# Reworked tail of the FFN output: final RMS norm, last accumulation order and output stores

A Trainium2 kernel in raw Bass, reviewed for correctness before it was run.

## The reference

~~~python
import math
import jax, jax.numpy as jnp
from jax import lax
import numpy as np
D_MODEL = 2048
BATCH = 1
SEQ = 256
DEPTH = 1
SB_HEADS = 4
SB_HEAD_DIM = 256
SB_WIDTH = SB_HEADS * SB_HEAD_DIM
Q_BLOCK = 128
K_BLOCK = 128
GM_GROUPS = 4
GM_CHUNK = 128
GM_WIDTH = 512
GM_GROUP_DIM = GM_WIDTH // GM_GROUPS
S5_WIDTH = 512
S5_GROUP_DIM = 16
S5_GROUPS = S5_WIDTH // S5_GROUP_DIM
S5_STATE = 64
S5_DT_MIN = 1e-3
S5_DT_MAX = 1e-1
N_BRANCH = 3
MEM_LEN = 256
X_HEADS = 4
X_HEAD_DIM = 128
X_WIDTH = X_HEADS * X_HEAD_DIM
FFN_HIDDEN = ((8 * D_MODEL + 3 * 256 - 1) // (3 * 256)) * 256
RMS_EPS = 1e-6
OFF_Q = SB_WIDTH
OFF_K = OFF_Q + SB_WIDTH
OFF_V = OFF_K + SB_WIDTH
OFF_GM = OFF_V + 2 * GM_WIDTH
OFF_S5 = OFF_GM + S5_WIDTH
N_IN = OFF_S5 + N_BRANCH * D_MODEL
kernel_name = "hybrid_sb_gmlp_s5_gated_block"
def rms_norm(x, gain):
    xf = x.astype(jnp.float32)
    y = xf * lax.rsqrt(jnp.mean(xf * xf, axis=-1, keepdims=True) + RMS_EPS)
    return (y * gain.astype(jnp.float32)).astype(x.dtype)
def stick_breaking_attention(q, k, v):
    b, h, s, dh = q.shape
    nb = s // Q_BLOCK
    scale = dh ** -0.5
    kb_idx = jnp.arange(K_BLOCK)
    u_strict = (kb_idx[:, None] > kb_idx[None, :]).astype(jnp.float32)
    outs = []
    for i in range(nb):
        klen = (i + 1) * Q_BLOCK
        nkb = klen // K_BLOCK
        qi = q[:, :, i * Q_BLOCK:(i + 1) * Q_BLOCK]
        ki = k[:, :, :klen]
        vi = v[:, :, :klen]
        z = jnp.einsum('bhqd,bhkd->bhqk', qi, ki, preferred_element_type=jnp.float32) * scale
        qpos = i * Q_BLOCK + jnp.arange(Q_BLOCK)
        mask = jnp.arange(klen)[None, :] < qpos[:, None]
        ls_neg = jax.nn.log_sigmoid(-z)
        log_1m = jnp.where(mask, ls_neg, 0.0).reshape(b, h, Q_BLOCK, nkb, K_BLOCK)
        local = jnp.einsum('bhqcj,js->bhqcs', log_1m, u_strict)
        blk = jnp.sum(log_1m, axis=-1)
        c_idx = jnp.arange(nkb)
        m_strict = (c_idx[:, None] > c_idx[None, :]).astype(jnp.float32)
        carry = jnp.einsum('bhqc,cd->bhqd', blk, m_strict)
        log_w = (z + ls_neg).reshape(b, h, Q_BLOCK, nkb, K_BLOCK) + local + carry[..., None]
        w = jnp.where(mask, jnp.exp(log_w.reshape(b, h, Q_BLOCK, klen)), 0.0)
        o = jnp.einsum('bhqk,bhkd->bhqd', w.astype(v.dtype), vi, preferred_element_type=jnp.float32)
        outs.append(o.astype(v.dtype))
    return jnp.concatenate(outs, axis=2)
def spatial_gating(uv, v_gain, w_s, b_s):
    u, v = jnp.split(uv, 2, axis=-1)
    v = rms_norm(v, v_gain)
    b, s, _ = v.shape
    vc = v.reshape(b, s // GM_CHUNK, GM_CHUNK, GM_GROUPS, GM_GROUP_DIM)
    causal = jnp.tril(jnp.ones((GM_CHUNK, GM_CHUNK), dtype=bool))
    w = jnp.where(causal[None], w_s, 0.0).astype(v.dtype)
    mixed = jnp.einsum('gts,bcsgd->bctgd', w, vc) + b_s.T.astype(v.dtype)[None, None, :, :, None]
    return u * mixed.reshape(b, s, GM_WIDTH)
def _ssm_combine(left, right):
    a1r, a1i, b1r, b1i = left
    a2r, a2i, b2r, b2i = right
    return (a2r * a1r - a2i * a1i,
            a2r * a1i + a2i * a1r,
            a2r * b1r - a2i * b1i + b2r,
            a2r * b1i + a2i * b1r + b2i)
def s5_layer(u, lam_re, lam_im, log_dt, b_re, b_im, c_re, c_im, d_skip, w_glu):
    bsz, s, _ = u.shape
    f32 = jnp.float32
    ug = u.reshape(bsz, s, S5_GROUPS, S5_GROUP_DIM).astype(f32)
    lr, li = lam_re.astype(f32), lam_im.astype(f32)
    dt = jnp.exp(log_dt.astype(f32))[:, None]
    mag = jnp.exp(lr * dt)
    a_re, a_im = mag * jnp.cos(li * dt), mag * jnp.sin(li * dt)
    den = lr * lr + li * li
    x_ = a_re - 1.0
    f_re = (x_ * lr + a_im * li) / den
    f_im = (a_im * lr - x_ * li) / den
    br, bi = b_re.astype(f32), b_im.astype(f32)
    bb_re = f_re[..., None] * br - f_im[..., None] * bi
    bb_im = f_re[..., None] * bi + f_im[..., None] * br
    bu_re = jnp.einsum('bsgc,gnc->bsgn', ug, bb_re)
    bu_im = jnp.einsum('bsgc,gnc->bsgn', ug, bb_im)
    shp = (1, s, S5_GROUPS, S5_STATE)
    ar = jnp.broadcast_to(a_re[None, None], shp)
    ai = jnp.broadcast_to(a_im[None, None], shp)
    _, _, x_re, x_im = lax.associative_scan(_ssm_combine, (ar, ai, bu_re, bu_im), axis=1)
    y = (jnp.einsum('bsgn,gcn->bsgc', x_re, c_re.astype(f32))
         - jnp.einsum('bsgn,gcn->bsgc', x_im, c_im.astype(f32))
         + d_skip.astype(f32).reshape(S5_GROUPS, S5_GROUP_DIM) * ug)
    y = jax.nn.gelu(y.reshape(bsz, s, S5_WIDTH)).astype(u.dtype)
    a, g = jnp.split(y @ w_glu, 2, axis=-1)
    return a * jax.nn.sigmoid(g)
def memory_cross_attention(h, mem_n, w_q, w_kv, w_o):
    b, s, _ = h.shape
    q = (h @ w_q).reshape(b, s, X_HEADS, X_HEAD_DIM)
    k, v = jnp.split(mem_n @ w_kv, 2, axis=-1)
    k = k.reshape(b, MEM_LEN, X_HEADS, X_HEAD_DIM)
    v = v.reshape(b, MEM_LEN, X_HEADS, X_HEAD_DIM)
    z = jnp.einsum('bshd,bmhd->bhsm', q, k, preferred_element_type=jnp.float32) * (X_HEAD_DIM ** -0.5)
    p = jax.nn.softmax(z, axis=-1).astype(v.dtype)
    o = jnp.einsum('bhsm,bmhd->bshd', p, v)
    return o.reshape(b, s, X_WIDTH) @ w_o
def setup_inputs(seed: int = 0) -> dict:
    key = jax.random.key(seed)
    ks = jax.random.split(key, 32)
    L, D = DEPTH, D_MODEL
    def nrm(k, shape, fan_in):
        return jax.random.normal(k, shape, jnp.float32) * (fan_in ** -0.5)
    def gain(k, shape):
        return 1.0 + 0.02 * jax.random.normal(k, shape, jnp.float32)
    n_idx = jnp.arange(S5_STATE, dtype=jnp.float32)
    return {
        "x": jax.random.normal(ks[0], (BATCH, SEQ, D), jnp.float32),
        "mem": jax.random.normal(ks[1], (BATCH, MEM_LEN, D), jnp.float32),
        "mix_pre_gain": gain(ks[2], (L, D)),
        "mix_post_gain": gain(ks[3], (L, D)),
        "w_in": nrm(ks[4], (L, D, N_IN), D),
        "gm_v_gain": gain(ks[5], (L, GM_WIDTH)),
        "gm_w_s": nrm(ks[6], (L, GM_GROUPS, GM_CHUNK, GM_CHUNK), GM_CHUNK),
        "gm_b_s": gain(ks[7], (L, GM_GROUPS, GM_CHUNK)),
        "s5_lam_re": -0.5 + 0.01 * jax.random.normal(ks[8], (L, S5_GROUPS, S5_STATE), jnp.float32),
        "s5_lam_im": jnp.pi * n_idx + 0.01 * jax.random.normal(ks[9], (L, S5_GROUPS, S5_STATE), jnp.float32),
        "s5_log_dt": jax.random.uniform(ks[10], (L, S5_GROUPS), jnp.float32,
                                        minval=math.log(S5_DT_MIN), maxval=math.log(S5_DT_MAX)),
        "s5_b_re": nrm(ks[11], (L, S5_GROUPS, S5_STATE, S5_GROUP_DIM), 2 * S5_GROUP_DIM),
        "s5_b_im": nrm(ks[12], (L, S5_GROUPS, S5_STATE, S5_GROUP_DIM), 2 * S5_GROUP_DIM),
        "s5_c_re": nrm(ks[13], (L, S5_GROUPS, S5_GROUP_DIM, S5_STATE), 2 * S5_STATE),
        "s5_c_im": nrm(ks[14], (L, S5_GROUPS, S5_GROUP_DIM, S5_STATE), 2 * S5_STATE),
        "s5_d": jax.random.normal(ks[15], (L, S5_WIDTH), jnp.float32),
        "s5_w_glu": nrm(ks[16], (L, S5_WIDTH, 2 * S5_WIDTH), S5_WIDTH),
        "w_br_a": nrm(ks[17], (L, SB_WIDTH, D), SB_WIDTH),
        "w_br_b": nrm(ks[18], (L, GM_WIDTH, D), GM_WIDTH),
        "w_br_c": nrm(ks[19], (L, S5_WIDTH, D), S5_WIDTH),
        "w_out": nrm(ks[20], (L, D, D), D),
        "xattn_pre_gain": gain(ks[21], (L, D)),
        "xattn_post_gain": gain(ks[22], (L, D)),
        "mem_gain": gain(ks[23], (L, D)),
        "w_xq": nrm(ks[24], (L, D, X_WIDTH), D),
        "w_xkv": nrm(ks[25], (L, D, 2 * X_WIDTH), D),
        "w_xo": nrm(ks[26], (L, X_WIDTH, D), X_WIDTH),
        "ffn_pre_gain": gain(ks[27], (L, D)),
        "ffn_post_gain": gain(ks[28], (L, D)),
        "w_ffn_in": nrm(ks[29], (L, D, 2 * FFN_HIDDEN), D),
        "w_ffn_out": nrm(ks[30], (L, FFN_HIDDEN, D), FFN_HIDDEN),
    }
def reference(x, mem, mix_pre_gain, mix_post_gain, w_in, gm_v_gain, gm_w_s, gm_b_s,
              s5_lam_re, s5_lam_im, s5_log_dt, s5_b_re, s5_b_im, s5_c_re, s5_c_im, s5_d,
              s5_w_glu, w_br_a, w_br_b, w_br_c, w_out, xattn_pre_gain, xattn_post_gain,
              mem_gain, w_xq, w_xkv, w_xo, ffn_pre_gain, ffn_post_gain, w_ffn_in, w_ffn_out):
    b, s, d = x.shape
    for l in range(DEPTH):
        h = rms_norm(x, mix_pre_gain[l])
        proj = h @ w_in[l]
        q, k, v, gm_uv, s5_u, gates = jnp.split(proj, [OFF_Q, OFF_K, OFF_V, OFF_GM, OFF_S5], axis=-1)
        to_heads = lambda t: t.reshape(b, s, SB_HEADS, SB_HEAD_DIM).transpose(0, 2, 1, 3)
        y_a = stick_breaking_attention(to_heads(q), to_heads(k), to_heads(v))
        y_a = y_a.transpose(0, 2, 1, 3).reshape(b, s, SB_WIDTH) @ w_br_a[l]
        y_b = spatial_gating(jax.nn.gelu(gm_uv), gm_v_gain[l], gm_w_s[l], gm_b_s[l]) @ w_br_b[l]
        y_c = s5_layer(s5_u, s5_lam_re[l], s5_lam_im[l], s5_log_dt[l], s5_b_re[l], s5_b_im[l],
                       s5_c_re[l], s5_c_im[l], s5_d[l], s5_w_glu[l]) @ w_br_c[l]
        g = jax.nn.sigmoid(gates).reshape(b, s, N_BRANCH, d)
        merged = g[:, :, 0] * y_a + g[:, :, 1] * y_b + g[:, :, 2] * y_c
        x = x + rms_norm(merged @ w_out[l], mix_post_gain[l])
        h = rms_norm(x, xattn_pre_gain[l])
        m = rms_norm(mem, mem_gain[l])
        x = x + rms_norm(memory_cross_attention(h, m, w_xq[l], w_xkv[l], w_xo[l]), xattn_post_gain[l])
        h = rms_norm(x, ffn_pre_gain[l])
        gt, up = jnp.split(h @ w_ffn_in[l], 2, axis=-1)
        x = x + rms_norm((jax.nn.silu(gt) * up) @ w_ffn_out[l], ffn_post_gain[l])
    return x
_drawn_inputs = setup_inputs
def setup_inputs(seed=0):
    import zlib
    import numpy as np
    out = dict(_drawn_inputs(seed))
    spreads = {}
    factors = {'mix_pre_gain': 2.837,
     'mix_post_gain': 3.756,
     'gm_v_gain': 8.0,
     'gm_b_s': 6.261,
     's5_lam_re': 64.0,
     's5_lam_im': 33.648,
     's5_log_dt': 34.648,
     's5_b_re': 46.504,
     's5_b_im': 46.784,
     's5_c_re': 46.2,
     's5_c_im': 47.792,
     'xattn_pre_gain': 4.467,
     'xattn_post_gain': 13.451,
     'mem_gain': 3.202,
     'ffn_pre_gain': 11.316,
     'ffn_post_gain': 21.761}
    for name, (base, spread) in spreads.items():
        noise = np.random.default_rng([zlib.crc32(name.encode()), seed]).standard_normal(out[name].shape)
        drawn = base * np.exp(spread * noise) if base else spread * noise
        out[name] = __import__('jax').numpy.asarray(drawn.astype(out[name].dtype))
    for name, factor in factors.items():
        out[name] = (out[name] * factor).astype(out[name].dtype)
    return out
~~~

## The kernel before

This version passed the check below.

Parts that the change does not touch are left out, as marked.

~~~python
from contextlib import ExitStack
import math
import concourse.bass as bass
from concourse import mybir
F32 = mybir.dt.float32
F32R = mybir.dt.float32r
BF16 = mybir.dt.bfloat16
ACT = mybir.ActivationFunctionType
ALU = mybir.AluOpType
AX = mybir.AxisListType
P = 128
HALVES = 2
SEQ = P * HALVES
D = 2048
NC = 512
KT = D // P
UK = 2
RING = 4
CU = KT // UK
HEADS, HDIM = 4, 256
GROUPS, GCHUNK = 4, 128
S5_PAIRS, S5_TILES = 16, 4
STATE, GCH = 64, 16
XHEADS, XDIM = 4, 128
FFN = 5632
OFF_GATES = 3072 + 1024 + 512
OFF_S5 = 3072 + 1024
EPS = 1e-6
U_S5, U_PRE, U_PROJ, U_MID, U_GLU, U_GATE = 0, 8, 32, 96, 104, 108
U_BR, U_OUT, U_MK, U_XQ, U_MV = 172, 204, 236, 244, 252
U_XO, U_FI, U_FO, U_END = 260, 268, 444, 532
G_S5, G_PRE, G_PROJ, G_MID, G_GLU, G_GATE, G_BR, G_OUT, G_MK, G_XQ, G_MV, G_XO, G_FI, G_FO = (
    0, 1, 4, 12, 13, 15, 23, 35, 39, 40, 41, 42, 46, 68)
T_GLU, T_BR, T_X1, T_X2, T_FFN = 0, 2, 10, 18, 26
N_X, N_GM, N_Y1, N_MEM, N_X1, N_Y2, N_X2, N_Y3 = range(8)
C_MIX, C_XAT, C_MEM, C_FFN, C_LRE, C_LIM, C_LDT, C_D, C_BS, C_END = 0, 16, 32, 48, 64, 80, 96, 112, 116, 120
TWO_PI = 2 * math.pi
PI_A = 6.28125
PI_B = 0.0019350051879882812
PI_C = TWO_PI - PI_A - PI_B
ROUND = 1.5 * 2 ** 23
PI_MAX = 3.1415925
class Chain:
    def __init__(self, engine, sem):
        self.engine, self.sem, self.count, self.offset = engine, sem, 0, 0
    def enter(self, reg, first, per):
        self.entered, self.per = self.count, per
        self.offset = (reg - first) * per if first else reg * per
    def leave(self, n):
        assert self.count - self.entered == self.per, (self.count - self.entered, self.per)
        self.count, self.offset = self.entered + n * self.per, 0
    def link(self, instruction):
        instruction.then_inc(self.sem, 1)
        self.count += 1
        self.engine.wait_ge(self.sem, self.offset + self.count)
def trunk(nc, units, x, x_t, mem, mem_t, columns, gm_ws_t, s5_b_t, s5_c_t, gm_v_gain,
          mix_post_gain, xattn_post_gain, ffn_post_gain, out):
    with ExitStack() as ctx:
        base = (nc.sbuf_base + 31) // 32 * 32
        KB = 1024
        def at(name, kb, shape, dt=F32):
            return nc.alloc_sbuf_tensor_at(name, [P] + shape, dt, offset=base + int(kb * KB))
        def ps(name, shape):
            return ctx.enter_context(nc.psum_tensor(name, shape, F32))
        def sem(name):
            return ctx.enter_context(nc.semaphore(name))
# ... lines 67 to 162 left out
        tr = ps("tr", [P, 2, NC])
        def bank(b, h):
            return acc[:, h] if b == 0 else tr[:, h] if b == 3 else side[:, 2 * (b - 1) + h]
        w_landed = [sem(f"w_landed{i}") for i in range(RING)]
# ... lines 167 to 185 left out
        gm_gelu, yc_ready = sem("gm_gelu"), sem("yc_ready")
        qkv_staged, qk_turned, qT_ready, kT_ready, z_done, z_ready, l_ready = (
            sem("qkv_staged"), sem("qk_turned"), sem("qT_ready"), sem("kT_ready"), sem("z_done"),
            sem("z_ready"), sem("l_ready"))
        sp_ready, tail_done, lw_ready, w_exp, wz_ready, ya_done, ya_hi, ya_lo = (
            sem("sp_ready"), sem("tail_done"), sem("lw_ready"), sem("w_exp"), sem("wz_ready"),
            sem("ya_done"), sem("ya_hi"), sem("ya_lo"))
        ws_landed, wsT_ready, mixed_done, yb_ready, yb_turned, yb_hi, yb_lo = (
            sem("ws_landed"), sem("wsT_ready"), sem("mixed_done"), sem("yb_ready"),
            sem("yb_turned"), sem("yb_hi"), sem("yb_lo"))
        mg_ready, xres_landed, gain_landed, mq_landed, m_raw_landed, mq_squared = (
            sem("mg_ready"), sem("xres_landed"), sem("gain_landed"), sem("mq_landed"), sem("m_raw_landed"),
            sem("mq_squared"))
        squared, x1_ready, x2_ready = sem("squared"), sem("x1_ready"), sem("x2_ready")
        k_turned, kx_ready, q_turned, qx_ready = sem("k_turned"), sem("kx_ready"), sem("q_turned"), sem("qx_ready")
        xz_done, xmax_ready, xexp_done, xp_ready, p_turned, pT_ready, xo_done, xo_hi, xo_lo = (
            sem("xz_done"), sem("xmax_ready"), sem("xexp_done"), sem("xp_ready"), sem("p_turned"),
            sem("pT_ready"), sem("xo_done"), sem("xo_hi"), sem("xo_lo"))
        y3_scaled, out_ready, out1_ready, out_landed = (
            sem("y3_scaled"), sem("out_ready"), sem("out1_ready"), sem("out_landed"))
        block = ctx.enter_context(nc.Block())
        x_v = x[0].rearrange("(h p) d -> p h d", p=P)
        mem_v = mem[0].rearrange("(h p) d -> p h d", p=P)
        out_v = out[0].rearrange("(h p) d -> p h d", p=P)
        @block.sync
        def _(sp_):
            def load(u, slot):
                if not isinstance(u, int) or u >= RING:
                    sp_.wait_ge(lo_ready, u - (RING - 1))
                src = units[u] if isinstance(u, int) else units[bass.ds(u, 1)].rearrange("o p n -> (o p) n")
                sp_.dma_start(raw[:, slot].rearrange("p a b -> p (a b)"), src).then_inc(w_landed[slot], 16)
            def load_x_turned(j):
                ks = slice(UK * j, UK * (j + 1))
                sp_.dma_start(x_raw[:, ks], x_t[:, ks]).then_inc(xT_landed[j], 16)
            def load_x(n):
                sp_.dma_start(x_tok[:, :, n * NC:(n + 1) * NC], x_v[:, :, n * NC:(n + 1) * NC]).then_inc(x_landed[n], 16)
            for j in range(RING):
                load_x_turned(j)
                load(j, j)
            for j in range(RING, CU):
                load_x_turned(j)
            for j in range(RING, CU):
                load(j, j % RING)
                load_x(j - RING)
            with sp_.Fori(CU // RING, U_END // RING) as i:
                for slot in range(RING):
                    load(i * RING + slot, slot)
            for h in range(HALVES):
                sp_.wait_ge(out_ready, h + 1)
                sp_.dma_start(out_v[:, h, 0:NC], xres[:, h, 0:NC]).then_inc(out_landed, 16)
            for n in range(1, 4):
                sp_.wait_ge(out_ready, n + 2)
                sp_.wait_ge(out1_ready, n)
                sp_.dma_start(out_v[:, :, n * NC:(n + 1) * NC], xres[:, :, n * NC:(n + 1) * NC]).then_inc(out_landed, 16)
            sp_.wait_ge(out_landed, 16 * 5)
        @block.gpsimd
        def _(pool):
            own = Chain(pool, pool_own)
            g = nc.gpsimd
            g.memset(warm[:], 0.0).then_inc(warm_ready, 1)
            g.memset(halfpi[:], math.pi / 2).then_inc(const_ready, 1)
            own.link(g.memset(ident[:], 0.0))
            g.affine_select(out=ident[:], in_=ident[:], compare_op=ALU.not_equal, fill=1.0, base=0,
                            pattern=[[-1, P]], channel_multiplier=1).then_inc(const_ready, 1)
            own.link(g.memset(ones[:], 1.0))
            g.affine_select(out=lt[:], in_=ones[:], compare_op=ALU.is_gt, fill=0.0, base=0,
                            pattern=[[1, P]], channel_multiplier=-1).then_inc(const_ready, 1)
            g.affine_select(out=gt[:], in_=ones[:], compare_op=ALU.is_gt, fill=0.0, base=0,
                            pattern=[[-1, P]], channel_multiplier=1).then_inc(const_ready, 1)
            g.affine_select(out=le[:], in_=ones[:], compare_op=ALU.is_ge, fill=0.0, base=0,
                            pattern=[[1, P]], channel_multiplier=-1).then_inc(const_ready, 1)
            g.dma_start(B_all[:], s5_b_t).then_inc(b_landed, 16)
            g.dma_start(C_all[:], s5_c_t).then_inc(c_landed, 16)
            pool.wait_ge(prm_sin, 2)
            own.link(g.memset(cosT[:, :, 0:1], 1.0))
            own.link(g.memset(sinT[:, :, 0:1], 0.0))
            for k in range(7):
                L = 1 << k
# ... lines 264 to 280 left out
            for h in range(HALVES):
                pool.wait_ge(acc_taken[h], G_S5 + 1)
            pool.wait_ge(b_landed, 16)
            stage_s5(0)
            with pool.Fori(1, S5_TILES) as i:
                pool.wait_ge(s5_turned, i)
                pool.wait_ge(s5_bu, i)
                stage_s5(i)
            def stage_head(i):
# ... lines 290 to 294 left out
            for h in range(HALVES):
                pool.wait_ge(acc_taken[h], G_MID)
            pool.wait_ge(gT_ready, 4)
            stage_head(0)
            load_ws(0)
            with pool.Fori(1, HEADS) as i:
                pool.wait_ge(ya_done, i)
                stage_head(i)
                pool.wait_ge(wsT_ready, i)
                load_ws(i)
            pool.wait_ge(yb_lo, 4)
            pool.wait_ge(ya_lo, 4)
            g.dma_start(xres[:], x_v).then_inc(xres_landed, 16)
            pool.wait_ge(mg_ready, 4)
            g.dma_start(m_raw[:], mem_t).then_inc(m_raw_landed, 16)
            g.dma_start(mq[:], mem_v).then_inc(mq_landed, 16)
            g.dma_start(post_gain[:], mix_post_gain[0:1].to_broadcast([P, D])).then_inc(gain_landed, 16)
            for h in range(HALVES):
                pool.wait_ge(acc_taken[h], G_OUT + 4)
            g.dma_start(post_gain[:], xattn_post_gain[0:1].to_broadcast([P, D])).then_inc(gain_landed, 16)
            pool.wait_ge(unit_used, U_FO)
            g.dma_start(post_gain3[:], ffn_post_gain[0:1].to_broadcast([P, D])).then_inc(gain_landed, 16)
            for n in range(1, 4):
                pool.wait_ge(y3_scaled, n)
                q = slice(n * NC, (n + 1) * NC)
                g.tensor_tensor(xres[:, 1, q], xres[:, 1, q], yg3[:, 1, q], ALU.add).then_inc(out1_ready, 1)
        @block.scalar
        def _(act):
            own = Chain(act, act_own)
            a_ = nc.scalar
            def r_of(n, h):
                return rstd[:, n, h:h + 1]
            def split(ub, qb, j):
                u = ub + j
                if isinstance(u, int) and u >= U_END:
                    return
                act.wait_ge(w_landed[j % RING], (qb + j // RING + 1) * 16)
                if not isinstance(u, int) or u >= RING:
                    act.wait_ge(unit_used, u - (RING - 1))
                a_.activation(w_hi[:, j % RING], raw[:, j % RING], ACT.Copy).then_inc(hi_ready, 1)
            def wait_acc(h, g, u_last):
                if h == 0:
                    act.wait_ge(acc0_full, g + 1)
                else:
                    act.wait_ge(unit_used, u_last + 1)
            def take(g, u_last, dst, func, norm=None, b=0):
                for h in range(HALVES):
                    wait_acc(h, g, u_last)
                    src = bank(b, h)
                    d = dst(h)
                    if len(d.shape) == 3:
                        src = src.rearrange("p (b c) -> p b c", c=P)
                    a_.activation(d, src, func, scale=r_of(norm, h) if norm is not None else 1.0).then_inc(acc_taken[h], 1)
            def square(g, u_last, n, col, before, b=0):
                for h in range(HALVES):
                    wait_acc(h, g, u_last)
                    a_.activation(junk[:], bank(b, h), ACT.Square,
                                  accum_out=ss[:, n % 4, h, bass.ds(col, 1)]).then_inc(squared, 1)
                    act.wait_ge(squared, before + (h + 1))
            def square_quarter(n, quarter, before):
                for h in range(HALVES):
                    a_.activation(junk[:], xres[:, h, quarter * NC:(quarter + 1) * NC], ACT.Square,
                                  accum_out=ss[:, n % 4, h, quarter:quarter + 1]).then_inc(squared, 1)
                    act.wait_ge(squared, before + h + 1)
            def turn_hi_parts(t, dst, k0, gain=None):
                for b in range(2):
                    act.wait_ge(turned, t + b + 1)
# ... lines 362 to 368 left out
                    last.then_inc(turn_hi, 1)
            def root(n, k):
                act.wait_ge(inv_ready, k + 1)
                a_.activation(rstd[:, n], inv[:, n], ACT.Sqrt).then_inc(rstd_ready, 1)
            def preload(k, func):
                a_.activation(scrap[:, k:k + 1], halfpi[:], func)
# ... lines 375 to 388 left out
            for j in range(CU):
# ... lines 390 to 393 left out
                if 1 <= j < 5:
                    act.wait_ge(x_landed[j - 1], 16)
                    for h in range(HALVES):
                        a_.activation(junk[:], x_tok[:, h, (j - 1) * NC:j * NC], ACT.Square,
                                      accum_out=ss[:, N_X % 4, h, j - 1:j]).then_inc(x_squared, 1)
                        act.wait_ge(x_squared, 2 * j - 1 + h)
                if j == 5:
# ... lines 401 to 407 left out
                if j == 7:
                    act.wait_ge(rstd_ready, 1)
                    take(G_S5, U_S5 + j, lambda h: s5u[:, :, h, :], ACT.Copy, N_X)
                split(U_S5, 0, j + RING)
# ... lines 412 to 421 left out
            with act.Fori(0, 4) as i:
                ub, qb = i * 16 + U_PROJ, i * 4 + U_PROJ // RING
                for j in range(16):
                    if j == 0:
                        act.wait_ge(s5_turned, i + 1)
                        a_.activation(uT[:], side[:, 0, 0:SEQ], ACT.Copy).then_inc(s5_uT, 1)
                    if j % CU == CU - 1:
                        c = j // CU
                        take(i * 2 + (G_PROJ + c), ub + j,
                             lambda h: proj[:, bass.ds(i * 8 + 4 * c, 4), h, :], ACT.Copy, N_X)
                    if j == 15:
                        act.wait_ge(s5_ysb, i + 1)
                        a_.activation(g_sb[:], y_sb[:], ACT.Gelu_apprx_tanh).then_inc(s5_gelu, 1)
                        act.wait_ge(s5_gelu, i + 1)
                        a_.activation(gT_hi[:, bass.ds(i, 1)].rearrange("p k t -> p (k t)"), g_sb[:], ACT.Copy).then_inc(gT_hi_ready, 1)
                    split(ub, qb, j + RING)
            def gelu_step(j):
# ... lines 439 to 493 left out
            for n in range(4):
                for j in range(CU):
# ... lines 496 to 501 left out
                    if j == 5:
                        act.wait_ge(mq_landed, 16)
                        q = slice(n * NC, (n + 1) * NC)
                        own.link(a_.activation(junk[:], mq[:, 0, q], ACT.Square, accum_out=ss[:, N_MEM % 4, 0, n:n + 1]))
                        a_.activation(junk[:], mq[:, 1, q], ACT.Square, accum_out=ss[:, N_MEM % 4, 1, n:n + 1]).then_inc(mq_squared, 1)
                        act.wait_ge(mq_squared, n + 1)
                    if j == 7:
                        square(G_OUT + n, U_OUT + CU * n + j, N_Y1, n, 2 * n + 2, n % 2)
                    split(U_OUT, U_OUT // RING, CU * n + j + RING)
            for j in range(CU):
# ... lines 512 to 517 left out
                if j == 7:
                    act.wait_ge(rstd_ready, 4)
                    take(G_MK, U_MK + j, lambda h: k_tok[:, h].rearrange("p a b -> p (a b)"), ACT.Copy, N_MEM)
                split(U_MK, U_MK // RING, j + RING)
            for j in range(CU):
# ... lines 523 to 526 left out
                if j == 2:
                    act.wait_ge(k_turned, 1)
                    a_.activation(kxT[:, 0:2].rearrange("p a b -> p (a b)"), side[:, 0], ACT.Copy).then_inc(kx_ready, 1)
                if j == 5:
                    root(N_X1, 4)
                if j == 7:
                    act.wait_ge(rstd_ready, 5)
                    take(G_XQ, U_XQ + j, lambda h: q_tok[:, h].rearrange("p a b -> p (a b)"), ACT.Copy, N_X1, 2)
                split(U_XQ, U_XQ // RING, j + RING)
# ... lines 536 to 542 left out
            for j in range(CU):
                if j == 0:
                    act.wait_ge(q_turned, 1)
                    a_.activation(qxT[:, 0:2].rearrange("p a b -> p (a b)"), side[:, 0], ACT.Copy).then_inc(qx_ready, 1)
                if j == 3:
                    act.wait_ge(xmax_ready, 1)
# ... lines 549 to 553 left out
                if j == 6:
                    for hd in range(2):
                        act.wait_ge(p_turned, hd + 1)
                        a_.activation(pT[:, hd].rearrange("p a b -> p (a b)"), side[:, hd], ACT.Copy).then_inc(pT_ready, 1)
                if j == 7:
                    take(G_MV, U_MV + j, lambda h: v_tok[:, h].rearrange("p a b -> p (a b)"), ACT.Copy, N_MEM)
                    for b in range(2):
                        act.wait_ge(xo_done, b + 1)
                        a_.activation(oT_hi[:, 2 * b:2 * b + 2].rearrange("p a b -> p (a b)"), tr[:, b], ACT.Copy).then_inc(xo_hi, 1)
                split(U_MV, U_MV // RING, j + RING)
            for j in range(8):
# ... lines 565 to 570 left out
            turn_hi_parts(T_X2 + 2, xT_hi, 4, C_FFN)
            def ffn_in(i, first):
                ub, qb = i * 16 + U_FI, i * 4 + U_FI // RING
                for j in range(16):
# ... lines 575 to 579 left out
                        root(N_X2, 6)
                    if not first and j == 3:
                        turn_hi_parts(i * 2 + (T_FFN - 2), hT_hi, i * 4 - 4)
                    if j == 7:
                        if first:
                            act.wait_ge(rstd_ready, 7)
                        for h in range(HALVES):
                            wait_acc(h, i * 2 + G_FI, ub + j)
                            a_.activation(silu_g[:, h], acc[:, h], ACT.Silu, scale=r_of(N_X2, h)).then_inc(acc_taken[h], 1)
                    split(ub, qb, j + RING)
            ffn_in(0, True)
            with act.Fori(1, 11) as i:
                ffn_in(i, False)
            preload(3, ACT.Sqrt)
            for n in range(4):
                for j in range(22 * n, 22 * n + 22):
                    if j == 2:
                        turn_hi_parts(T_FFN + 20, hT_hi, 40)
                    if j == 22 * n + 21:
                        square(G_FO + n, U_FO + j, N_Y3, n, 34 + 2 * n, n % 2)
                    split(U_FO, U_FO // RING, j + RING)
            root(N_Y3, 7)
            act.wait_ge(rstd_ready, 8)
            for n in range(1, 4):
                act.wait_ge(acc_taken[1], G_FO + (n + 1))
                q = slice(n * NC, (n + 1) * NC)
                a_.activation(yg3[:, 1, q], yg3[:, 1, q], ACT.Copy, scale=r_of(N_Y3, 1)).then_inc(y3_scaled, 1)
        @block.vector
        def _(dve):
            own = Chain(dve, dve_own)
            v_ = nc.vector
            def split(ub, j):
                u = ub + j
                if isinstance(u, int) and u >= U_END:
                    return
                s = j % RING
                dve.wait_ge(hi_ready, u + 1)
                v_.tensor_tensor(w_lo[:, s], raw[:, s], w_hi[:, s].bitcast(F32), ALU.subtract).then_inc(lo_ready, 1)
            def wait_acc(h, g, u_last):
                if h == 0:
                    dve.wait_ge(acc0_full, g + 1)
                else:
                    dve.wait_ge(unit_used, u_last + 1)
            def turn_lo_parts(t, dst_hi, dst_lo, k0, gain=None, k0_gain=None):
                for b in range(2):
                    dve.wait_ge(turn_hi, t + b + 1)
# ... lines 626 to 637 left out
            def inverse(n, width, squares):
                if squares:
                    dve.wait_ge(squared, squares)
                parts = 1 if n == N_GM else 4
                own.link(v_.tensor_reduce(inv[:, n], ss[:, n % 4, :, 0:parts], AX.X, ALU.add))
                own.link(v_.tensor_scalar(inv[:, n], inv[:, n], 1.0 / width, EPS, ALU.mult, ALU.add))
                v_.reciprocal(inv[:, n], inv[:, n]).then_inc(inv_ready, 1)
            def gained(sq, dst, gain, col, b=0, norm=None):
                for h in range(HALVES):
                    dve.wait_ge(squared, sq + h)
                    if norm is not None and h == 1:
                        inverse(norm, D, 0)
                    v_.tensor_tensor(dst[:, h, bass.ds(col, NC)], bank(b, h), gain[:, bass.ds(col, NC)],
                                     ALU.mult).then_inc(acc_taken[h], 1)
            def residual(n, src, norm, ready, g_end):
                for h in range(HALVES):
                    if n == 3:
                        dve.wait_ge(acc_taken[h], g_end)
                    q = slice(n * NC, (n + 1) * NC)
                    last = v_.scalar_tensor_tensor(xres[:, h, q], src[:, h, q], rstd[:, norm, h:h + 1],
# ... lines 658 to 869 left out
            def branches(i, before):
                ub = i * 8 + U_BR
                for j in range(8):
# ... lines 873 to 876 left out
                    if j in (3, 5, 7):
                        br = (j - 3) // 2
                        for h in range(HALVES):
# ... lines 880 to 883 left out
                            if br == 0:
                                v_.tensor_tensor(mg[:, h], bank(br, h), gate, ALU.mult).then_inc(acc_taken[h], 1)
                            else:
                                v_.tensor_tensor(mt[:], bank(br, h), gate, ALU.mult).then_inc(acc_taken[h], 1)
                                dve.wait_ge(acc_taken[h], i * 3 + (G_BR + br + 1))
                                last = v_.tensor_tensor(mg[:, h], mg[:, h], mt[:], ALU.add)
                                if br == 2 and h == 1:
# ... lines 891 to 912 left out
            for j in range(CU):
                if j == 0:
                    dve.wait_ge(rstd_ready, 3)
                    dve.wait_ge(xres_landed, 16)
                if 1 <= j < 5:
# ... lines 918 to 933 left out
            MX, NB, SUM, INV = range(4)
            for j in range(CU):
# ... lines 936 to 938 left out
                if j == 2:
                    dve.wait_ge(xz_done, 1)
                    own.link(v_.tensor_reduce(xsm[:, MX], side[:].rearrange("p a (h m) -> p (a h) m", h=2), AX.X, ALU.max))
                    v_.tensor_scalar(xsm[:, NB], xsm[:, MX], -(XDIM ** -0.5), None, ALU.mult).then_inc(xmax_ready, 1)
                if j in (4, 5):
                    for hd in (0, 1) if j == 4 else (2, 3):
# ... lines 945 to 959 left out
            for j in range(8):
# ... lines 961 to 964 left out
                if j == 7:
                    dve.wait_ge(rstd_ready, 6)
                    residual(0, yg, N_Y2, x2_ready, G_XO + 4)
                    residual(1, yg, N_Y2, x2_ready, G_XO + 4)
# ... lines 969 to 971 left out
            turn_lo_parts(T_X2 + 2, xT_hi, xT_lo, 4, C_FFN)
            def ffn_in(i, first):
                ub = i * 16 + U_FI
                for j in range(16):
# ... lines 976 to 982 left out
                        turn_lo_parts(i * 2 + (T_FFN - 2), hT_hi, hT_lo, i * 4 - 4)
                    if j == 15:
                        if first:
                            dve.wait_ge(rstd_ready, 7)
                        for h in range(HALVES):
                            wait_acc(h, i * 2 + (G_FI + 1), ub + j)
                            dve.wait_ge(acc_taken[h], i * 2 + (G_FI + 1))
                            last = v_.scalar_tensor_tensor(hb[:, h], bank(1, h), rstd[:, N_X2, h:h + 1], silu_g[:, h],
                                                           ALU.mult, ALU.mult)
                            last.then_inc(acc_taken[h], 1)
                    split(ub, j + RING)
            ffn_in(0, True)
            with dve.Fori(1, 11) as i:
                ffn_in(i, False)
            for n in range(4):
                for j in range(22 * n, 22 * n + 22):
                    if j == 2:
                        turn_lo_parts(T_FFN + 20, hT_hi, hT_lo, 40)
                    if j == 22 * n + 21:
                        if n == 0:
                            dve.wait_ge(gain_landed, 48)
                        gained(35 + 2 * n, yg3, post_gain3, n * NC, n % 2, N_Y3 if n == 3 else None)
                    split(U_FO, j + RING)
            dve.wait_ge(rstd_ready, 8)
            for n in range(4):
                for h in range(HALVES if n == 0 else 1):
                    if n == 3:
                        dve.wait_ge(acc_taken[h], G_FO + 4)
                    q = slice(n * NC, (n + 1) * NC)
                    v_.scalar_tensor_tensor(xres[:, h, q], yg3[:, h, q], rstd[:, N_Y3, h:h + 1],
                                            xres[:, h, q], ALU.mult, ALU.add).then_inc(out_ready, 1)
        @block.tensor
        def _(pe):
            def chunk(ub, j0, g, units, hi, lo, side_step=None, first=True, last=True, k0=0, b=0, lag=1):
                for j in range(units):
                    s = (j0 + j) % RING
                    pe.wait_ge(lo_ready, ub + (j0 + j + 1))
                    for h in range(HALVES):
                        if first and j == 0 and lag:
                            pe.wait_ge(acc_taken[h], g + (1 - lag))
                        tok = slice(h * P, (h + 1) * P)
                        for k in range(UK):
                            kt = k0 + UK * j + k
                            begin, end = first and j == 0 and k == 0, last and j == units - 1 and k == UK - 1
                            pe.matmul(bank(b, h), hi[:, kt, tok], w_hi[:, s, k], start=begin, stop=False)
                            pe.matmul(bank(b, h), hi[:, kt, tok], w_lo[:, s, k], start=False, stop=False)
                            mm = pe.matmul(bank(b, h), lo[:, kt, tok], w_hi[:, s, k], start=False, stop=end)
                        if h == 0 and last and j == units - 1:
                            mm.then_inc(acc0_full, 1)
                    mm.then_inc(unit_used, 1)
                    if side_step is not None:
                        side_step(j0 + j)
# ... lines 1035 to 1051 left out
            with pe.Fori(0, 4) as i:
                def s5_step(j):
# ... lines 1054 to 1058 left out
                    if j == 2:
                        pe.wait_ge(s5_uT, i + 1)
                        for r in range(2):
                            for q in range(4):
                                rws = slice(32 * q, 32 * q + 32)
                                mm = pe.matmul(side[:, q, r * SEQ:(r + 1) * SEQ], B_st[rws, r], uT[rws, :], start=True, stop=True)
                        mm.then_inc(s5_bu, 1)
                    if j == 15:
                        pe.wait_ge(s5_x, i + 1)
                        for r, part in enumerate((m1, v_im)):
                            for q in range(4):
                                rws = slice(32 * q, 32 * q + 32)
                                mm = pe.matmul(tr[rws, 1, 0:SEQ], Cp[:, r, rws], part[:, q], start=(r == 0), stop=(r == 1))
                        mm.then_inc(s5_y, 1)
                for c in range(2):
                    chunk(i * 16 + U_PROJ, CU * c, i * 2 + (G_PROJ + c), CU, xT_hi, xT_lo, s5_step)
# ... lines 1075 to 1078 left out
            with pe.Fori(0, 4) as i:
                def head_step(j):
# ... lines 1081 to 1087 left out
                    if j == 3:
# ... lines 1089 to 1092 left out
                        for dc in range(2):
                            mm = pe.matmul(side[:, 2, SEQ:SEQ + P], kT[:, dc, P:], qT[:, dc, P:], start=(dc == 0), stop=(dc == 1))
                        mm.then_inc(z_done, 1)
                    if j == 5:
                        pe.wait_ge(wsT_ready, i + 1)
                        for c in range(2):
                            mm = pe.matmul(side[:, 1, c * P:(1 + c) * P], wsT[:],
                                           proj[:, bass.ds(i + 28, 1), c].rearrange("p o c -> p (o c)"), start=True, stop=True)
                        mm.then_inc(mixed_done, 1)
                    if j == 7:
                        pe.wait_ge(sp_ready, i + 1)
# ... lines 1104 to 1111 left out
                    if j == 12:
                        pe.wait_ge(wz_ready, i + 1)
                        for dc in range(2):
                            pe.matmul(side[:, 2, dc * SEQ:(dc + 1) * SEQ], v_st[:, dc, 0], wz[:, 0:SEQ], start=True, stop=False)
                            mm = pe.matmul(side[:, 2, dc * SEQ + P:(dc + 1) * SEQ], v_st[:, dc, 1], wz[:, SEQ:], start=False, stop=True)
                        mm.then_inc(ya_done, 1)
                for c in range(2):
                    chunk(i * 16 + U_GATE, CU * c, i * 2 + (G_GATE + c), CU, xT_hi, xT_lo, head_step, b=3 * c, lag=2)
            def branches(i, before):
                def step(j):
# ... lines 1122 to 1124 left out
                    if j == 2 and not before:
                        for h in range(HALVES):
                            pe.wait_ge(acc_taken[h], G_BR)
                        turn(T_GLU, yc[:])
                ub = i * 8 + U_BR
# ... lines 1130 to 1163 left out
            def k_step(j):
                if j == 1:
                    for h in range(HALVES):
                        pe.wait_ge(acc_taken[h], G_MK + 1)
                    heads_turned(k_tok, k_turned)
            for n in range(4):
                pe.wait_ge(turn_lo, T_X1 + 2 * n + 2)
                chunk(U_XQ, 2 * n, G_XQ, 2, xT_hi, xT_lo, k_step, first=(n == 0), last=(n == 3), k0=4 * n, b=2, lag=2)
            def soft_step(j):
                if j == 0:
                    for h in range(HALVES):
                        pe.wait_ge(acc_taken[h], G_XQ + 1)
                    pe.wait_ge(kx_ready, 2)
                    heads_turned(q_tok, q_turned)
                if j == 2:
                    pe.wait_ge(qx_ready, 2)
                    for hd in range(XHEADS):
                        for h in range(HALVES):
                            mm = pe.matmul(side[:, hd, h * SEQ:(h + 1) * SEQ], qxT[:, hd, h * P:(h + 1) * P], kxT[:, hd], start=True, stop=True)
                    mm.then_inc(xz_done, 1)
                if j == 6:
                    for hd in range(XHEADS):
# ... lines 1186 to 1193 left out
            for pair in range(2):
                for m in range(2):
                    pe.wait_ge(acc_taken[m], G_MV + 1)
                    for b in range(2):
                        mm = pe.matmul(tr[:, b, pair * SEQ:(pair + 1) * SEQ], v_tok[:, m, 2 * b + pair], pT[:, 2 * b + pair, m],
                                       start=(m == 0), stop=(m == 1))
                        if pair == 1 and m == 1:
                            mm.then_inc(xo_done, 1)
            for k in range(2):
                pe.wait_ge(xo_lo, k + 1)
# ... lines 1204 to 1211 left out
            for n in range(4):
                pe.wait_ge(turn_lo, T_X2 + 2 * n + 2)
                chunk(U_FI, 2 * n, G_FI, 2, xT_hi, xT_lo, first=(n == 0), last=(n == 3), k0=4 * n)
                if n < 2:
                    x2_turn(n + 2)
            def ffn_in(i, first):
                def step(j):
                    if j == 2:
                        for h in range(HALVES):
                            pe.wait_ge(acc_taken[h], i * 2 + G_FI)
                        turn(i * 2 + (T_FFN - 2), hb[:])
                if not first:
                    chunk(i * 16 + U_FI, 0, i * 2 + G_FI, CU, xT_hi, xT_lo, step, lag=2)
                chunk(i * 16 + U_FI, CU, i * 2 + (G_FI + 1), CU, xT_hi, xT_lo, b=1, lag=2)
            ffn_in(0, True)
            with pe.Fori(1, 11) as i:
                ffn_in(i, False)
            def last_step(j):
                if j == 1:
                    for h in range(HALVES):
                        pe.wait_ge(acc_taken[h], G_FO)
                    turn(T_FFN + 20, hb[:])
            pe.wait_ge(turn_lo, T_FFN + 20)
            for n in range(4):
                chunk(U_FO, 22 * n, G_FO + n, 20, hT_hi, hT_lo, last_step, last=False, b=n % 2, lag=2)
                if n == 0:
                    pe.wait_ge(turn_lo, T_FFN + 22)
                chunk(U_FO, 22 * n + 20, G_FO + n, 2, hT_hi, hT_lo, first=False, k0=20 * UK, b=n % 2)
def kernel(**inputs):
    import numpy as _np
    import concourse.bacc as _bacc
    from concourse import mybir as _mybir
    from concourse.bass_utils import run_bass_kernel_spmd as _run
    x = {name: _np.asarray(a) for name, a in inputs.items()}
    def column_chunk(w, col, k0=0, k1=None):
        part = w[0, k0 * P:None if k1 is None else k1 * P, col:col + NC]
        return part.reshape(-1, UK, P, NC).transpose(0, 2, 1, 3).reshape(-1, P, UK * NC)
    w_in = x["w_in"]
    gate = [column_chunk(w_in, OFF_GATES + c * NC) for c in range(12)]
    order = [column_chunk(w_in, OFF_S5), gate[8], gate[9], gate[10]]
    order += [column_chunk(w_in, c * NC) for c in range(8)]
    order += [gate[11]] + [column_chunk(x["s5_w_glu"], c * NC) for c in range(2)] + gate[:8]
    for i in range(4):
        order += [column_chunk(x[name], i * NC) for name in ("w_br_a", "w_br_b", "w_br_c")]
    order += [column_chunk(x["w_out"], i * NC) for i in range(4)]
    order += [column_chunk(x["w_xkv"], 0), column_chunk(x["w_xq"], 0), column_chunk(x["w_xkv"], NC)]
# ... lines 1258 to 1288 left out
    for name, a in laid.items():
        a = _np.ascontiguousarray(a)
        arrays[f"in_{name}"] = a
        args.append(nc.dram_tensor(f"in_{name}", a.shape, _mybir.dt.from_np(a.dtype), kind="ExternalInput").ap())
    args.append(nc.dram_tensor("out_0", (1, SEQ, D), F32, kind="ExternalOutput").ap())
# ... lines 1294 to 1297 left out
~~~

## The change

The change shortens the end of the kernel, after the last FFN weight unit arrives. TensorE finishes token half 0 of the last column group over the final four weight units before it starts half 1, so half 0's norm, residual and stores overlap half 1's matmuls. The sum of squares of the first three column groups is reduced early on VectorE. ScalarE then folds in the last group with one Sqrt whose bias is that partial mean, and VectorE takes the reciprocal, applies gain and residual in wide pieces and releases five output DMAs, so the Pool and ScalarE share of the old tail goes away.

~~~diff
--- before.py
+++ after.py
@@ -33,8 +33,9 @@
     0, 1, 4, 12, 13, 15, 23, 35, 39, 40, 41, 42, 46, 68)
 T_GLU, T_BR, T_X1, T_X2, T_FFN = 0, 2, 10, 18, 26
 N_X, N_GM, N_Y1, N_MEM, N_X1, N_Y2, N_X2, N_Y3 = range(8)
 C_MIX, C_XAT, C_MEM, C_FFN, C_LRE, C_LIM, C_LDT, C_D, C_BS, C_END = 0, 16, 32, 48, 64, 80, 96, 112, 116, 120
+OUT_PARTS = ((0, 0, 1024), (0, 1024, 2048), (1, 0, 1024), (1, 1024, 1536), (1, 1536, 2048))
 TWO_PI = 2 * math.pi
 PI_A = 6.28125
 PI_B = 0.0019350051879882812
 PI_C = TWO_PI - PI_A - PI_B
@@ -200,10 +201,9 @@
         k_turned, kx_ready, q_turned, qx_ready = sem("k_turned"), sem("kx_ready"), sem("q_turned"), sem("qx_ready")
         xz_done, xmax_ready, xexp_done, xp_ready, p_turned, pT_ready, xo_done, xo_hi, xo_lo = (
             sem("xz_done"), sem("xmax_ready"), sem("xexp_done"), sem("xp_ready"), sem("p_turned"),
             sem("pT_ready"), sem("xo_done"), sem("xo_hi"), sem("xo_lo"))
-        y3_scaled, out_ready, out1_ready, out_landed = (
-            sem("y3_scaled"), sem("out_ready"), sem("out1_ready"), sem("out_landed"))
+        y3_part, y3_std, out_ready, out_landed = sem("y3_part"), sem("y3_std"), sem("out_ready"), sem("out_landed")
         block = ctx.enter_context(nc.Block())
         x_v = x[0].rearrange("(h p) d -> p h d", p=P)
         mem_v = mem[0].rearrange("(h p) d -> p h d", p=P)
         out_v = out[0].rearrange("(h p) d -> p h d", p=P)
@@ -229,16 +229,12 @@
                 load_x(j - RING)
             with sp_.Fori(CU // RING, U_END // RING) as i:
                 for slot in range(RING):
                     load(i * RING + slot, slot)
-            for h in range(HALVES):
-                sp_.wait_ge(out_ready, h + 1)
-                sp_.dma_start(out_v[:, h, 0:NC], xres[:, h, 0:NC]).then_inc(out_landed, 16)
-            for n in range(1, 4):
-                sp_.wait_ge(out_ready, n + 2)
-                sp_.wait_ge(out1_ready, n)
-                sp_.dma_start(out_v[:, :, n * NC:(n + 1) * NC], xres[:, :, n * NC:(n + 1) * NC]).then_inc(out_landed, 16)
-            sp_.wait_ge(out_landed, 16 * 5)
+            for k, (h, c0, c1) in enumerate(OUT_PARTS):
+                sp_.wait_ge(out_ready, k + 1)
+                sp_.dma_start(out_v[:, h, c0:c1], xres[:, h, c0:c1]).then_inc(out_landed, 16)
+            sp_.wait_ge(out_landed, 16 * len(OUT_PARTS))
         @block.gpsimd
         def _(pool):
             own = Chain(pool, pool_own)
             g = nc.gpsimd
@@ -313,12 +309,8 @@
                 pool.wait_ge(acc_taken[h], G_OUT + 4)
             g.dma_start(post_gain[:], xattn_post_gain[0:1].to_broadcast([P, D])).then_inc(gain_landed, 16)
             pool.wait_ge(unit_used, U_FO)
             g.dma_start(post_gain3[:], ffn_post_gain[0:1].to_broadcast([P, D])).then_inc(gain_landed, 16)
-            for n in range(1, 4):
-                pool.wait_ge(y3_scaled, n)
-                q = slice(n * NC, (n + 1) * NC)
-                g.tensor_tensor(xres[:, 1, q], xres[:, 1, q], yg3[:, 1, q], ALU.add).then_inc(out1_ready, 1)
         @block.scalar
         def _(act):
             own = Chain(act, act_own)
             a_ = nc.scalar
@@ -594,17 +586,18 @@
             for n in range(4):
                 for j in range(22 * n, 22 * n + 22):
                     if j == 2:
                         turn_hi_parts(T_FFN + 20, hT_hi, 40)
-                    if j == 22 * n + 21:
+                    if j == 22 * n + 21 and n < 3:
                         square(G_FO + n, U_FO + j, N_Y3, n, 34 + 2 * n, n % 2)
                     split(U_FO, U_FO // RING, j + RING)
-            root(N_Y3, 7)
-            act.wait_ge(rstd_ready, 8)
-            for n in range(1, 4):
-                act.wait_ge(acc_taken[1], G_FO + (n + 1))
-                q = slice(n * NC, (n + 1) * NC)
-                a_.activation(yg3[:, 1, q], yg3[:, 1, q], ACT.Copy, scale=r_of(N_Y3, 1)).then_inc(y3_scaled, 1)
+            act.wait_ge(y3_part, 1)
+            for h in range(HALVES):
+                wait_acc(h, G_FO + 3, U_END - 1)
+                a_.activation(junk[:], bank(1, h), ACT.Square, accum_out=ss[:, N_Y3 % 4, h, 3:4]).then_inc(squared, 1)
+                act.wait_ge(squared, 41 + h)
+                a_.activation(rstd[:, N_Y3, h:h + 1], ss[:, N_Y3 % 4, h, 3:4], ACT.Sqrt, scale=1.0 / D,
+                              bias=inv[:, N_Y3, h:h + 1]).then_inc(y3_std, 1)
         @block.vector
         def _(dve):
             own = Chain(dve, dve_own)
             v_ = nc.vector
@@ -997,21 +990,25 @@
             for n in range(4):
                 for j in range(22 * n, 22 * n + 22):
                     if j == 2:
                         turn_lo_parts(T_FFN + 20, hT_hi, hT_lo, 40)
-                    if j == 22 * n + 21:
+                    if j == 22 * n + 21 and n < 3:
                         if n == 0:
                             dve.wait_ge(gain_landed, 48)
-                        gained(35 + 2 * n, yg3, post_gain3, n * NC, n % 2, N_Y3 if n == 3 else None)
+                        gained(35 + 2 * n, yg3, post_gain3, n * NC, n % 2)
+                    if j == 70:
+                        own.link(v_.tensor_reduce(inv[:, N_Y3], ss[:, N_Y3 % 4, :, 0:3], AX.X, ALU.add))
+                        v_.tensor_scalar(inv[:, N_Y3], inv[:, N_Y3], 1.0 / D, EPS, ALU.mult, ALU.add).then_inc(y3_part, 1)
                     split(U_FO, j + RING)
-            dve.wait_ge(rstd_ready, 8)
-            for n in range(4):
-                for h in range(HALVES if n == 0 else 1):
-                    if n == 3:
-                        dve.wait_ge(acc_taken[h], G_FO + 4)
-                    q = slice(n * NC, (n + 1) * NC)
-                    v_.scalar_tensor_tensor(xres[:, h, q], yg3[:, h, q], rstd[:, N_Y3, h:h + 1],
-                                            xres[:, h, q], ALU.mult, ALU.add).then_inc(out_ready, 1)
+            for h in range(HALVES):
+                wait_acc(h, G_FO + 3, U_END - 1)
+                own.link(v_.tensor_tensor(yg3[:, h, 3 * NC:], bank(1, h), post_gain3[:, 3 * NC:], ALU.mult))
+                dve.wait_ge(y3_std, h + 1)
+                own.link(v_.reciprocal(rstd[:, N_Y3, h:h + 1], rstd[:, N_Y3, h:h + 1]))
+                for half, c0, c1 in OUT_PARTS:
+                    if half == h:
+                        v_.scalar_tensor_tensor(xres[:, h, c0:c1], yg3[:, h, c0:c1], rstd[:, N_Y3, h:h + 1],
+                                                xres[:, h, c0:c1], ALU.mult, ALU.add).then_inc(out_ready, 1)
         @block.tensor
         def _(pe):
             def chunk(ub, j0, g, units, hi, lo, side_step=None, first=True, last=True, k0=0, b=0, lag=1):
                 for j in range(units):
@@ -1232,12 +1229,29 @@
                         pe.wait_ge(acc_taken[h], G_FO)
                     turn(T_FFN + 20, hb[:])
             pe.wait_ge(turn_lo, T_FFN + 20)
             for n in range(4):
-                chunk(U_FO, 22 * n, G_FO + n, 20, hT_hi, hT_lo, last_step, last=False, b=n % 2, lag=2)
+                units_in_order = 18 if n == 3 else 20
+                chunk(U_FO, 22 * n, G_FO + n, units_in_order, hT_hi, hT_lo, last_step, last=False, b=n % 2, lag=2)
                 if n == 0:
                     pe.wait_ge(turn_lo, T_FFN + 22)
-                chunk(U_FO, 22 * n + 20, G_FO + n, 2, hT_hi, hT_lo, first=False, k0=20 * UK, b=n % 2)
+                if n < 3:
+                    chunk(U_FO, 22 * n + 20, G_FO + n, 2, hT_hi, hT_lo, first=False, k0=20 * UK, b=n % 2)
+            for h in range(HALVES):
+                tok = slice(h * P, (h + 1) * P)
+                for j in range(18, 22):
+                    s = (66 + j) % RING
+                    if h == 0:
+                        pe.wait_ge(lo_ready, U_FO + 66 + j + 1)
+                    for k in range(UK):
+                        kt = UK * j + k
+                        pe.matmul(bank(1, h), hT_hi[:, kt, tok], w_hi[:, s, k], start=False, stop=False)
+                        pe.matmul(bank(1, h), hT_hi[:, kt, tok], w_lo[:, s, k], start=False, stop=False)
+                        mm = pe.matmul(bank(1, h), hT_lo[:, kt, tok], w_hi[:, s, k], start=False, stop=(j == 21 and k == 1))
+                    if h == 1:
+                        mm.then_inc(unit_used, 1)
+                    elif j == 21:
+                        mm.then_inc(acc0_full, 1)
 def kernel(**inputs):
     import numpy as _np
     import concourse.bacc as _bacc
     from concourse import mybir as _mybir
~~~

## The check

The check is the build for the chip, then a run in the instruction-level simulator with its race detector on. The run must end, and the outputs must be finite and agree with the reference within bounds. The ways it can end:

A. it passes
B. a data race: two accesses to the same memory (SBUF, PSUM or DRAM) that nothing orders, a PSUM bank conflict among them
C. a semaphore race: a wait that different increments can meet, or an increment or clear that is not ordered with a wait and can change what the wait sees
D. deadlock or hang: instructions wait on each other for ever, whether the build finds the cycle, the simulator stops, or the run times out
E. NaN or inf turns up in an output or on the way
F. wrong values: finite, but they differ from the reference by more than the check allows
G. a read of memory that was never written or still holds another tile's data, or an access out of bounds
H. the build refuses the kernel: no space, an operand or instruction that the hardware rules do not allow, or a check of the builder such as low-precision accumulation
I. the chip stops the program with an error

## The review, before the run

**Least trusted: the last accumulator, `bank(1, h)`, i.e. `side[:, h]`, one 2 KiB bank per half.**
- ScalarE runs `wait_acc(h, G_FO + 3, U_END - 1)` and then `a_.activation(junk[:], bank(1, h), ACT.Square, ...)`.
- VectorE runs the same `wait_acc(h, G_FO + 3, U_END - 1)` and then `v_.tensor_tensor(yg3[:, h, 3 * NC:], bank(1, h), ...)`.
- For h=0 both are released by `acc0_full` reaching 72. For h=1 both are released by `unit_used` reaching 532.
- ScalarE's extra wait, `y3_part`, was met about 14 units earlier. VectorE's wait on `y3_std` comes only after its PSUM read.
- So the two engines start reading all 128 partitions of one bank together, for about half a microsecond each. No semaphore orders them.

The old `gained` had `dve.wait_ge(squared, sq + h)` before the same read, which put VectorE after ScalarE. Groups n = 0..2 keep that wait; n = 3 loses it. The Trainium skill's PSUM page counts two engines on one bank and quadrant as a collision even when both only read. The values need no order here, so the open question is whether the race detector reports a read against a read. The visible code elsewhere serialises such pairs or gives each engine its own bank.

**Ring and deadlock.** The held units are 528..531, in slots 0..3.
- ScalarE's split of unit 531 needs `unit_used` ≥ 528. The 18-unit chunk of n=3 ends with unit 527 and gives exactly that.
- The PE waits on `lo_ready` reach 444+66+21+1 = 532, VectorE's full count.
- The h=1 pass adds the last four `unit_used` increments, for 532 in total. No cycle.

**Accumulation.** `kt = UK * j + k` covers 36..43, the end of 44 tiles. Only the first chunk starts the group, `last=False` keeps it open, and stop falls on j=21, k=1 per half. The chunk's lag-2 wait is `acc_taken` ≥ 70, which n=1's `gained` supplies. `acc0_full` gets its single increment at j=21 of h=0.

**Counts.** `squared` stands at 40 after n=2, so waits 41 and 42 match. VectorE waited for 40 at j=65, before the j=70 reduction of `ss[..., 0:3]`. Nothing visible still waits for `rstd_ready` 8, `inv_ready` 8 or `acc_taken` at G_FO+4. `y3_std` goes 1, 2 against `h + 1`. `out_ready` makes five increments in `OUT_PARTS` order, against five DMAs and a wait of 80.

**Same-engine order.** The reduction is linked before `tensor_scalar`. The last gain product and the reciprocal are linked before the residual reads them. Earlier `yg3` columns precede those waits in VectorE's order, as in the old tail. `junk` is reused only after a `squared` wait.

**SBUF hazards.** `rstd[:, N_Y3, h]` is split by half, so ScalarE writing half 1 does not meet VectorE's half 0. Column 3 of `ss` is written after `y3_part`, hence after the reduction. Each output DMA reads a disjoint slice of `xres` that is already final. Pool no longer touches `xres` at the end.

**Numerics and legality.** The result is 1/sqrt(ss3/D + (ss012/D + EPS)), the same norm. Bias is a [P,1] fp32 operand. The Sqrt table is preloaded and the three-way split product is unchanged. Each VectorE gain product has one PSUM input. Shapes [P,2,3]→[P,2], [P,512] and [P,1024] agree.

Everything except the shared bank read closes. That pair is unordered in both halves and overlaps in time.

A 0.33, B 0.59, C 0.01, D 0.02, E 0.01, F 0.02, G 0.01, H 0.01, I 0.00

Forecast: B

## The result

The version failed with a data race.

~~~text
PsumBankConflict: PSUM bank conflict (core 0): Activation READ(side) and the earlier DVE READ(side) both use PSUM bank 2, partitions 0-31, and nothing orders them: the earlier instruction is DVE instruction #1044 and engine Activation is only synchronized with DVE instructions through #1043. Two engines may not access one 2048-byte PSUM bank within the same 32-partition quadrant at the same time, reads included and whether or not their bytes overlap (here partitions 0-127 on DVE and 0-127 on Activation): the bank is one single-ported RAM per partition and the hardware does not arbitrate. On trn2 the NEFF runs to completion and NRT reports TRAINIUM_NC_ERROR_TYPE_PSUM_COLLISION (NRT_EXEC_COMPLETED_WITH_ERR, code 1004), a colliding read can return corrupted data and a colliding Activation or DVE write is mostly dropped; measured for every pairing of a PE write, an Activation read or write and a DVE read or write in one block, clean across quadrants and across banks. Order the two with a semaphore wait, or put them on different banks. (neuron-cc's scheduler fences such pairs, in a pass concourse does not run; Tile serializes the accesses to each PSUM bank.)
Prior Instruction I-3482 : DVE TensorTensor wait:S[acc0_full]>=72 out=[dt.float32@yg3_128_set+1536:[[4096, 128], [1, 512]]] in=[dt.float32@side_set:[[2048, 128], [1, 512]], dt.float32@post_gain3_129_set+1536:[[2048, 128], [1, 512]]] op=AluOpType.mult  update:S[dve_own]++1
Current Instruction I-1973 : ACT Activation wait:S[acc0_full]>=72 out=[dt.float32@junk_130_set:[[512, 128], [1, 512]], dt.float32@ss_137_set+27:[[32, 128], [1, 1]]] in=[dt.float32@side_set:[[2048, 128], [1, 512]], 0, 1, 0] func=ActivationFunctionType.Square  update:S[squared]++1
~~~

## The repair

A later version passed the same check. Against the failing version:

~~~diff
--- before.py
+++ after.py
@@ -994,19 +994,19 @@
                     if j == 22 * n + 21 and n < 3:
                         if n == 0:
                             dve.wait_ge(gain_landed, 48)
                         gained(35 + 2 * n, yg3, post_gain3, n * NC, n % 2)
                     if j == 70:
                         own.link(v_.tensor_reduce(inv[:, N_Y3], ss[:, N_Y3 % 4, :, 0:3], AX.X, ALU.add))
                         v_.tensor_scalar(inv[:, N_Y3], inv[:, N_Y3], 1.0 / D, EPS, ALU.mult, ALU.add).then_inc(y3_part, 1)
                     split(U_FO, j + RING)
             for h in range(HALVES):
-                wait_acc(h, G_FO + 3, U_END - 1)
+                dve.wait_ge(squared, 41 + h)
                 own.link(v_.tensor_tensor(yg3[:, h, 3 * NC:], bank(1, h), post_gain3[:, 3 * NC:], ALU.mult))
                 dve.wait_ge(y3_std, h + 1)
                 own.link(v_.reciprocal(rstd[:, N_Y3, h:h + 1], rstd[:, N_Y3, h:h + 1]))
                 for half, c0, c1 in OUT_PARTS:
                     if half == h:
                         v_.scalar_tensor_tensor(xres[:, h, c0:c1], yg3[:, h, c0:c1], rstd[:, N_Y3, h:h + 1],
                                                 xres[:, h, c0:c1], ALU.mult, ALU.add).then_inc(out_ready, 1)
         @block.tensor
         def _(pe):
~~~

## Why

**The fault.** Two engines read one PSUM bank with nothing between them.
- ScalarE, at the tail: `wait_acc(h, G_FO + 3, U_END - 1)`, then `a_.activation(junk[:], bank(1, h), ACT.Square, ...)`.
- VectorE, at the tail: the same `wait_acc(h, G_FO + 3, U_END - 1)`, then `own.link(v_.tensor_tensor(yg3[:, h, 3 * NC:], bank(1, h), ...))`.

**Matching the message to the code.** For h=0, `wait_acc` waits for `acc0_full` to reach G_FO + 3 + 1 = 68 + 4 = 72. Both printed instructions carry `wait:S[acc0_full]>=72`. `bank(1, 0)` is `side[:, 0]`, and both read `side_set` at offset 0. The output `yg3_128_set+1536` is column 3 × 512 of half 0. The output `ss_137_set+27` fits row 7 % 4 = 3, half 0, column 3: 3·8 + 0·4 + 3 = 27. So the reported pair is the h=0 trip.

**Why nothing orders them.** One PE increment releases both engines. ScalarE's other wait, `act.wait_ge(y3_part, 1)`, is met by VectorE's j == 70 step, long before this read. Through `acc0_full`, ScalarE also knows of the VectorE splits that PE waited for; the last is unit 531's. In the code that split is the last VectorE engine instruction before the gain product. This agrees with "only synchronized with DVE instructions through #1043" against a conflict at #1044; that #1043 is this split is an inference.

In the other direction, VectorE waits on `y3_std` only after its PSUM read. The h=1 trip has the same shape, with `unit_used` at 532 as the shared release; the single report shown does not name it.

**Where the order was lost.** The old code served group n = 3 through `gained`, which opens with `dve.wait_ge(squared, sq + h)`. That wait placed VectorE's read after ScalarE's Square. The change limits `gained` to n < 3 and gives the last group a plain `wait_acc`.

**The repair.** One line changes: `wait_acc(h, G_FO + 3, U_END - 1)` on VectorE becomes `dve.wait_ge(squared, 41 + h)`.
- `squared` stands at 40 after n = 2, since `square` there waits up to 38 + 2. ScalarE's Square on half 0 makes it 41 and on half 1 makes it 42. Each increment rides on the reading instruction itself, so it marks the end of that read.
- The wait also covers the accumulation. The Square itself ran only after `acc0_full` ≥ 72 or `unit_used` ≥ 532, so dropping the PE wait on VectorE loses nothing.
- No cycle arises. Neither Square waits for anything in VectorE's tail loop; `y3_part` is signalled before that loop begins.

This is a cure: the two reads can no longer overlap, in either half. The cost is that the gain product starts after the Square instead of beside it. It can still run beside ScalarE's Sqrt, which reads only SBUF. No timing is shown.

**What has nothing to do with it.** The repair leaves alone the half-by-half matmul order, the 18-unit chunk, the early reduction, the Sqrt with `inv` as bias, the reciprocal and the five stores over `OUT_PARTS`. The later version passed the same check with them all unchanged.

**Not settled.** Whether h=1 would have been reported had only h=0 been ordered was not run.

## On a chip

Very likely it would do harm. The Trainium skill's PSUM page records that a ScalarE read against a VectorE read of one bank and quadrant raised the collision error in every trn2 execute of its overlapping streams and mostly returned wrong data; the tool message names the same error, code 1004, and says that a colliding read can return corrupted data. Both reads here start from the same semaphore, so overlap is likely, though this kernel was not run on a chip.

## The review in hindsight

The review was right on the letter, the pair and the cause. The deciding step was to ask what releases each reader of `bank(1, h)`, find the same `acc0_full` ≥ 72 on both sides, and compare with the `dve.wait_ge(squared, sq + h)` that `gained` had carried.

One remark was too mild: "The values need no order here". No data flows between the two reads, but the PSUM page it relied on says colliding reads mostly return wrong data, so on a chip the values do depend on an order.

A third of the weight stayed on a pass, over whether the detector reports a read against a read. The result shows that it does: the message says "reads included and whether or not their bytes overlap". The old code's care in ordering VectorE's read after ScalarE's, with no data passing between them through the bank, hinted at that rule, though the same wait also let `acc_taken` stand for both readers and, for n = 3, covered the `ss` values that `inverse` read.

## What to carry to other kernels

When a change moves a consumer of a PSUM bank out of a helper, list every wait the helper made and ask what each one ordered, beyond the producer's data. Two engines released by the same matmul increment are not ordered with each other by it, and unordered reads of one bank and quadrant by two engines are a conflict. Check that the second reader waits on an increment that shows the first reader's instruction complete, such as one carried by that instruction itself, at a count that other increments cannot reach; that wait also covers the matmul the first reader waited for. Check too that any later write to the bank waits for both reads.
